# A change to a kernel

A Trainium2 kernel in raw Bass. Each change is traced through the code before it is run; then its result is given, and at the end why.

## The inputs

From the reference program:

~~~python
D_MODEL = 1024
BATCH = 1
SEQ = 512
DEPTH = 1
CONV_CH = D_MODEL
CONV_WIDTH = 31
N_HEADS = 16
HEAD_DIM = 64
ATTN_DIM = N_HEADS * HEAD_DIM
DILATION_GROUPS = ((128, 1), (512, 4), (2048, 16))
ATTN_BLOCK = 128
D_FF = 2816
FFN_CONV_WIDTH = 3
EPS = 1e-6
SPLITS = (2 * CONV_CH, 2 * CONV_CH + ATTN_DIM, 2 * CONV_CH + 2 * ATTN_DIM, 2 * CONV_CH + 3 * ATTN_DIM)
IN_COLS = 2 * CONV_CH + 3 * ATTN_DIM + 2 * D_MODEL
DEPTH_2 = 2
CHUNK = 64
Q_BLOCK = 128
N_MIXERS = 3
HEAD_DIM_2 = D_MODEL // N_HEADS
INNER = N_HEADS * HEAD_DIM_2
IDX_HEADS = 8
IDX_DIM = 64
TOPK_MAX = 256
DIFF_HEADS = N_HEADS // 2
DIFF_DIM = HEAD_DIM_2
ROPE_THETA = 10000.0
LN_EPS = 1e-5
RMS_EPS = 1e-5
ALPHA = (2.0 * DEPTH_2) ** 0.25
BETA = (8.0 * DEPTH_2) ** -0.25
A_IN = 4 * INNER + IDX_HEADS * IDX_DIM + IDX_HEADS + IDX_DIM
B_IN = 4 * INNER
C_IN = 4 * INNER
_drawn_inputs = setup_inputs
def setup_inputs(seed=0):
    out = dict(first_inputs(seed))
    for name, value in second_inputs(seed + 1).items():
        if name != "x":
            out[name + "_2"] = value
    return out
def setup_inputs(seed=0):
    import zlib
    import numpy as np
    out = dict(_drawn_inputs(seed))
    spreads = {}
    factors = {'gate_b': 8.0, 'conv_b': 3.847, 'q_norm_g': 3.914, 'k_norm_g': 3.407, 'ffn_conv_b': 3.867}
    for name, (base, spread) in spreads.items():
        noise = np.random.default_rng([zlib.crc32(name.encode()), seed]).standard_normal(out[name].shape)
        drawn = base * np.exp(spread * noise) if base else spread * noise
        out[name] = __import__('jax').numpy.asarray(drawn.astype(out[name].dtype))
    for name, factor in factors.items():
        out[name] = (out[name] * factor).astype(out[name].dtype)
    return out
~~~

## The kernel

This version passes the check below. Parts that the changes do not touch are left out, as marked.

~~~python
from contextlib import ExitStack
import concourse.bass as bass
import numpy as np
from concourse import mybir
ACT = mybir.ActivationFunctionType
ALU = mybir.AluOpType
AX = mybir.AxisListType
F32 = mybir.dt.float32
F32R = mybir.dt.float32r
S, D, KB, TB = 512, 1024, 8, 4
HEADS, HD = 16, 64
TAPS = 31
NF = 22
FPARTS = ((0, 8), (8, 16), (16, 22))
IDX = 8
EPS = 1e-6
LN_EPS = 1e-5
ALPHA = 4.0 ** 0.25
BIG = 1e30
MARK = -3e38
NHL = 8
NRAW = 3
NGB = 9
CONV_TAPS = (2, 3, 3, 4)
GATES = tuple(range(8, 16)) + tuple(range(8))
SUM1_AFTER = 6
FRONT = lambda va1, tiles: (tiles("q", 0) + va1[:4] + tiles("k", 0) + va1[4:] + tiles("q", 1) + tiles("g", 0)
                            + tiles("k", 1) + tiles("g", 1) + tiles("g", 2) + tiles("g", 3) + tiles("q", 2)[:1])
G_SLOT = [0] * 11 + [1] + [2, 2, 2, 1]
QK_SLOT = [2] * 11 + [1] + [0] * 4
TURN_US = 2.5
STACK_LOW = (0, -1)
TOPK_EACH = 4
SPLIT_MAX = 2
PQ0, PK0, PQ4, PK4 = 2, 4, 3, 5
SUM_ON_POOL = {"": (), "a": range(7), "b": range(7)}
B_SLOT = [3] * 10 + [2] * 6
LOAD_LATER = {"": 4, "a": 1, "b": 1}
SCORE_BANKS = {"": ((4, 2, 3), (4, 2, 3)), "a": ((2, 3, 4, 5), (2, 3, 4, 5)), "b": ((2, 3, 4, 5), (2, 3, 4, 5))}
TILE_BANKS = {"a": (0, 1, 7), "b": (0, 1, 7)}
VECS = [("gate_b", 16), ("conv_w", 8 * TAPS), ("conv_b", 8), ("conv_g", 8), ("g2", 8),
        ("fw", 3 * 2 * NF), ("fb", 2 * NF), ("qg", 1), ("kg", 1)]
VOFF = {}
_n = 0
for _name, _k in VECS:
    VOFF[_name] = _n
    _n += _k
NVEC = _n
OB = {3: 0, 2: 512, 0: 896, 1: 1024}
OT = {0: 0, 1: 512, 3: 896, 2: 1024}
UNITS = ((0, 512, (3,)), (512, 1024, (2, 0)), (1024, 1280, (1,)))
TUNITS = ((0, 512, (0,)), (512, 1024, (1, 3)), (1024, 1280, (2,)))
TOK = {"q0": ("w_in", 2048), "k0": ("w_in", 3072), "v0": ("w_in", 4096),
# ... lines 54 to 75 left out
FEAT = ("glug", "gluv", "gate", "ao", "co", "wo", "upv", "upg", "down0", "down1", "down2", "idx",
        "aq", "ak", "ag", "bq", "bk", "bg")
HALVES = lambda name, t: [(name, t, n) for n in range(2)]
def wide(name):
    return [(name, tb, k0, k0 + 4) for k0 in (0, 4) for tb in range(TB)]
def tall(name):
    return [(name, tb, 2 * k, 2 * k + 2) for tb in range(TB) for k in range(4)]
def pairwise(a, s, b, t):
    return [(a, s, 0), (b, t, 0), (a, s, 1), (b, t, 1)]
def weave_heads(h, chunks, prep=(), x="", heads=range(16)):
    n = len(chunks) // 2
    c, d = list(chunks[:n]), list(chunks[n:])
    S = [("S" + x, h, u) for u in range(3) if h in heads]
    T = [("T" + x, h - 1, u) for u in range(3) if h - 1 in heads]
    A = [("A" + x, h - 2) for _ in range(1) if h - 2 in heads]
    return S + list(prep[:1]) + c + A + T + list(prep[1:]) + d
def make_plan():
    p = [("q0", tb, kb, kb + 1) for kb in range(KB) for tb in range(TB)]
    k0, v0 = wide("k0"), [("v0", tb, a, b) for a, b in ((0, 4), (4, 6), (6, 8)) for tb in range(TB)]
# ... lines 95 to 159 left out
        at = 0
# ... lines 161 to 176 left out
PLAN = make_plan()
def tiles_in_order():
    seen = []
    for x in PLAN:
        key = (x[0],) if x[0] in TOK else x[:2] if x[0] in FEAT else None
        if key and key not in seen:
            seen.append(key)
    return seen
def units_of(key):
    if key[0] in TOK:
        name, c = TOK[key[0]]
        return [("tok", name, c, 2 * i, 2 * i + 2) for i in range(4)]
    name, c, k0, k1 = feat_source(*key)
    return [("feat", name, c, k0, k1)]
def weight_order():
    return [u for key in tiles_in_order() for u in units_of(key)]
# ... lines 193 to 222 left out
    def used_in(self, x):
        if x[0] in TOK:
            return self.of[x[:1]][x[2]:x[3]]
        if x[0] in FEAT:
            return self.of[x[:2]][x[2]:x[2] + 1]
        return []
W = Weights()
# ... lines 230 to 289 left out
BANK = banks_in_order()
TAPS_IN_ORDER = [(t, k) for p in range(4) for k in range(29, -1, -1) for t in (2 * p, 2 * p + 1)]
def conv_plan():
    end = PLAN.index(("sum", 1)) - 2
    first, second = PLAN.index(("q1", 0, 0, 4)), PLAN.index(("gate", GATES[0], 0))
    third = PLAN.index(("ao", 0, 0))
    at, n = {}, 0
# ... lines 297 to 304 left out
CONV_AT = conv_plan()
def square_plan():
    start, end, at = PLAN.index(("ao", 0, 0)), PLAN.index(("sum", 1)) - 1, {}
    done = {TAPS_IN_ORDER[n][0]: i for i in CONV_AT for n in CONV_AT[i] if TAPS_IN_ORDER[n][1] == 0}
    for t in range(8):
        i = max(done[t] + 1, start + t)
        while PLAN[i][0] not in FEAT and i < end:
            i += 1
        at.setdefault(min(i, end), []).append(t)
    return at
SQUARE_AT = square_plan()
def turn_plan():
    us = lambda x: 2.7 if x[0] in FEAT or x[0] in TOK else 0.4 if x[0][0] in "ST" else 1.1
    at = {}
    for i, x in enumerate(PLAN):
        if x[0] in ("aq", "ak") and x[2] == 1:
            j, t = i + 1, 0.0
            while t < TURN_US or (PLAN[j - 1][0] != "Sa" and ("Sa", 0, 0) in PLAN[:i]) or PLAN[j][0] == "Sa":
                t += us(PLAN[j])
                j += 1
            at[j] = 2 * x[1] + (x[0] == "ak")
    return at
TURN_AT = turn_plan()
HEADS_A = PLAN.index(("Sa", 0, 0))
TURN_SUM_AT = {i + int(n < 4): n for i, n in TURN_AT.items()}
TURN_HIGH_AT = {i + 1: n for i, n in TURN_SUM_AT.items()}
TURN_LOW_AT = {i + 2: n for i, n in TURN_SUM_AT.items()}
STACK_LOW_AT = {i + STACK_LOW[n > 3]: n for i, n in TURN_LOW_AT.items()}
def normal_plan():
    at = {}
    for i, x in enumerate(PLAN):
        if x[0] in ("S", "Sa") and x[2] == 2:
            at[i + 1 + (PLAN[i + 1][0] in FEAT)] = x[:2]
    return at
NORMAL_AT = normal_plan()
def split_plan():
    at, queue = {}, []
    for i, x in enumerate(PLAN):
        queue += [k + NHL for k in W.freed.get(i, ()) if k + NHL < W.n]
        n = SPLIT_MAX if x[0] in TOK or x[0] in FEAT or i + 1 == len(PLAN) else 0
        at[i], queue = queue[:n], queue[n:]
    assert not queue
    return at
SPLIT_AT = split_plan()
def load_plan():
    at, last, later = {}, 0, 1
    for i, x in enumerate(PLAN):
        if x[0] in ("S", "Sa", "Sb"):
            later = LOAD_LATER[x[0][1:]]
        elif x[0] not in FEAT and x[0][0] not in "STAP":
            later = 1
        last = max(last, i + later)
        at.setdefault(last, []).extend(SPLIT_AT[i])
    return at
LOAD_AT = load_plan()
def close_plan(x):
    at = {}
    for p in range(8):
        i = max(PLAN.index(("A" + x, 2 * p + 1)), PLAN.index((x + "g", p, 1)))
        at.setdefault(i, []).append(p)
    return at
CLOSE = {"a": close_plan("a"), "b": close_plan("b")}
closed_on_pool = lambda p: p < 7
CLOSE_HIGH = {x: {i + (3 if closed_on_pool(pairs[0]) else 1): pairs for i, pairs in CLOSE[x].items()} for x in CLOSE}
CLOSE_LOW = {x: {i + (4 if closed_on_pool(pairs[0]) else 2): pairs for i, pairs in CLOSE[x].items()} for x in CLOSE}
class Signal:
    def __init__(self, sem, by=1):
        self.sem, self.by, self.n, self.value = sem, by, 0, {}
    def tick(self, *steps):
        self.n += self.by
        for s in steps:
            self.value[s if isinstance(s, tuple) else (s,)] = self.n
        return self.sem, self.by
    def at(self, *step):
        return self.sem, self.value.get(step, -1)
class Waits:
    def __init__(self, e):
        self.e, self.reached = e, {}
    def wait_ge(self, sem, value):
        if self.reached.get(sem.name, 0) < value:
            self.reached[sem.name] = value
            self.e.wait_ge(sem, value)
class Walk:
    def step(self, *args, **kw):
        return self
# ... lines 390 to 392 left out
def build_two_blocks(nc, wst, xt, vecs, idn, bias, rope, ropek, ropef, lnt, scratch, out):
    ctx = ExitStack()
    def place(name, addr, cols, dt=F32):
        hold = nc.sbuf_tensor("below_" + name, [128, addr // 4], F32)
        if addr:
            hold.__enter__()
        own = nc.sbuf_tensor(name, [128, cols], dt)
        t = own.__enter__()
        own.__exit__(None, None, None)
        if addr:
            hold.__exit__(None, None, None)
        return t
    def signal(name, by=1):
        return Signal(ctx.enter_context(nc.semaphore(name)), by)
    ident = place("ident", 0, 128)
    strict = place("strict", 512, 128)
    ones = place("ones", 1024, 128)
    vec = place("vec", 1536, NVEC)
    SM = 1536 + 4 * NVEC + 32 - (4 * NVEC) % 32
    small = place("small", SM, 256)
    RB = SM + 1024
# ... lines 414 to 420 left out
    XA = A2 + 2048 * NHL
    xh, xl = place("xh", XA, 4096, F32R), place("xl", XA + 16384, 4096, F32R)
    AT = XA + 32768
    fresh = [place(f"fresh{i}", AT + 14336 * i, 512, F32R) for i in range(2)]
    stacks = [place(f"stack{i}", AT + 2048 + 2048 * i, 512, F32R) for i in range(6)]
    PTA = AT + 16384
    pth, ptl = place("pth", PTA, 1280, F32R), place("ptl", PTA + 5120, 1280, F32R)
    PA = PTA + 10240
    pbuf = [place(f"p{i}", PA + 5120 * i, 1280) for i in range(2)]
    UA = PA + 10240
    utab = [place(f"u{i}", UA + 2048 * i, 512) for i in range(2)]
    R = UA + 5120
    END = 212832
    tmp = [place(f"tmp{i}", END - 2048 * (i + 1), 512) for i in range(2)]
    tmpr = [place(f"tmpr{i}", END - 2048 * (i + 1), 512, F32R) for i in range(2)]
    banks = [ctx.enter_context(nc.psum_tensor(f"bank{i}", [128, 512], F32)) for i in range(8)]
    def parts(h, l):
        return [(h[:, 512 * kb:512 * kb + 512], l[:, 512 * kb:512 * kb + 512]) for kb in range(KB)]
    def qkv_tensors(tag, base):
        return {"q": place("q" + tag, base, 2048), "k": place("k" + tag, base + 8192, 2048),
                "v": place("v" + tag, base + 16384, 4096, F32R)}
    XS = parts(xh, xl)
# ... lines 443 to 446 left out
    G = [qkv_tensors("0", R)] * 2
    ofull = place("ofull", R + 32768, 4096)
    nsq = [ofull[:, 512 * i:512 * i + 512] for i in (6, 7)]
    WB = 2176
    cbuf = [place(f"cbuf{i}", R + 49152 + WB * i, 30 + S) for i in range(8)]
    gb = [place(f"gb{i}", R + 66560 + 2048 * i, 512) for i in range(7)] + tmp
    oh, ol = place("oh", R, 4096, F32R), place("ol", R + 16384, 4096, F32R)
    OS = parts(oh, ol)
# ... lines 455 to 459 left out
    AS = parts(acth, actl)
    x1 = place("x1", R, 4096)
    mh, ml = place("mh", R + 16384, 4096, F32R), place("ml", R + 49152, 4096, F32R)
    MS = parts(mh, ml)
# ... lines 464 to 466 left out
    NU, NA = 3, 9
# ... lines 468 to 486 left out
    ob = [place(f"ob{p}", R + 16384 + 2048 * p, 512) for p in range(8)]
    ogh, ogl = place("ogh", R, 4096, F32R), place("ogl", R + 16384, 4096, F32R)
    OG = parts(ogh, ogl)
    ropf = place("ropf", R + 43008, 1024)
    turn = [(sgb[7], ob[7]), (place("turn0", RB, 512), place("turn1", R + 47104, 512))]
    turnr = [place("turnr0", R + 30720, 512, F32R), place("turnr1", R + 47104, 512, F32R)]
    halves = {"Pq": fresh, "Pk": tmpr, "aq": [fresh[0], turnr[0]], "ak": [tmpr[1], turnr[1]],
              "bq": [fresh[0], place("rbr", RB, 512, F32R)], "bk": tmpr}
    lnw = [place(f"lnw{i}", AT, 2048) for i in range(2)]
    rows = [[place(f"rows{n}{i}", AT + 8192 + 4096 * i, 1024) for i in range(TB)] for n in range(2)]
    second = place("second", 1024, 512)
    stick = [pbuf[0], mtab]
    part = [pbuf[1], place("part1", R + 43008, 1280)]
    def col(name, i=0):
        return vec[:, VOFF[name] + i:VOFF[name] + i + 1]
    def sm(c, n=4):
        return small[:, c:c + n]
    RT, RT2, RC, VAR = 16, 20, 24, 28
    NHALF, QGS = small[:, 0:8], small[:, 32:33]
    NEG, DEN, REC = small[:, 40:48], small[:, 48:56], small[:, 56:64]
    STAT = [small[:, 64 + 24 * i:88 + 24 * i] for i in range(4)]
    HGB, WI = small[:, 160:176], small[:, 176:208]
    A64, B64 = slice(0, 64), slice(64, 128)
    heads8 = lambda ap: ap.rearrange("p (h x) -> p h x", h=8)
    def v_parts(V, tb):
        v = heads8(V[:, 1024 * tb:1024 * tb + 1024])
        return v[:, :, 0:64], v[:, :, 64:128]
    PJ = signal("s_projection_done")
    PH = signal("s_heads_done")
    WHI = signal("s_weight_hi")
    WLO = signal("s_weight_lo_vector")
    WLP = signal("s_weight_lo_pool")
    AC = signal("s_scalar_done")
    DV = signal("s_vector_done")
    PL = signal("s_pool_done")
    LX = [signal(f"s_x{kb}", 16) for kb in range(KB)]
    LW = [signal(f"s_raw{i}", 16) for i in range(NRAW)]
    LFIRST = [signal(f"s_first{i}", 16) for i in range(2)]
    LVEC, LID, LSTRICT = signal("s_vec", 16), signal("s_id", 16), signal("s_strict", 16)
    LU = [signal(f"s_u{i}", 16) for i in range(2)]
    LX1 = [signal(f"s_x1{kb}", 16) for kb in range(KB)]
    STACK = {(k, s, r): signal(f"s_stack_{k}{s}{r}", 16) for k in "qk" for s in range(2) for r in range(2)}
    LQI = [signal(f"s_qi{p}", 16) for p in range(4)]
    TURN = [signal(f"s_turn{i}", 16) for i in range(2)]
    PARK = [signal(f"s_park{t}", 16) for t in range(8)]
    LROPK, LROPT, LROPF = signal("s_ropk", 16), signal("s_ropt", 16), signal("s_ropf", 16)
    LROW = [[signal(f"s_row{n}{i}", 16) for i in range(TB)] for n in range(2)]
    LGB = [signal(f"s_gb{n}", 16) for n in range(2)]
    SX3 = [signal(f"s_x3{i}", 16) for i in range(TB)]
    SOUT = [[signal(f"s_out{i}{j}", 16) for j in range(2)] for i in range(TB)]
    every = ([PJ, PH, WHI, WLO, WLP, AC, DV, PL, LVEC, LID, LSTRICT, LROPK, LROPT, LROPF] + LX + LW + LFIRST + LU + LX1
             + list(STACK.values()) + LQI + TURN + PARK + sum(LROW, []) + LGB + SX3 + sum(SOUT, []))
    alone = range(W.of["glug", 0][0], W.of["co", 0][0])
    scaled_on_act = [("S", h) for h in range(1, 8)]
    conv_bank = lambda t: banks[(5, 7)[t % 2]]
    first_xn = ("glug", 0, 0), ("glug", 0, 1)
    on_pool = lambda k: k in alone or k >= W.of["va1",][0] or k % 3 == 2
    lo_of = lambda k: (WLP if on_pool(k) else WLO).at(k)
    def head_out(name, h):
        o = ofull[:, 512 * (h // 2):512 * (h // 2) + 512] if len(name) == 1 else ob[h // 2]
        return o[64 * (h % 2):64 * (h % 2) + 64, :]
    sum_of = lambda x, h: (PL if h // 2 in SUM_ON_POOL[x] else DV).at("o" + x, h)
    def tensor_program(e):
        w = Waits(e)
        held = {}
        def feat(x, xs, bank):
            name, t, n = x
            k = W.of[x[:2]][n]
            nk, g = feat_source(name, t)[3] - feat_source(name, t)[2], 4 * n
            cnt = W.cols[k] // 128
# ... lines 557 to 579 left out
        def free(b):
            for sem, value in held.get(b, ()):
                w.wait_ge(sem, value)
        def scores(stack, h, u, bank, strictly=False):
            r = h % 2
            a, z, bs = UNITS[u]
            for b in bs:
                n = 128 * (b + 1)
                o = bank[:, OB[b] - a:OB[b] - a + n]
                q = slice(128 * b, 128 * b + 128)
                e.matmul(o, stack[r][:, q], stack[2 + r][:, 0:n], start=True, stop=False)
                m = e.matmul(o, stack[r][:, q], stack[4 + r][:, 0:n], start=False, stop=not strictly)
                if strictly:
                    m = e.matmul(o[:, 128 * b:128 * b + 128], ident_r[:, :], strict_r[:, :], start=False, stop=True)
            return m
        def turned(P, u, bank):
            a, z, js = TUNITS[u]
            for j in js:
                for b in range(j, 4):
                    o = OT[j] - a + 128 * (b - j)
                    m = e.transpose(bank[:, o:o + 128], P[:, OB[b] + 128 * j:OB[b] + 128 * j + 128], ident[:, :])
            return m
        def applied(V, hv):
            for j in range(4):
                n = 512 - 128 * j
                v = V[:, (8 * j + hv) * 128:(8 * j + hv) * 128 + 128]
                e.matmul(banks[6][:, 128 * j:512], v, pth[:, OT[j]:OT[j] + n], start=j == 0, stop=False)
                m = e.matmul(banks[6][:, 128 * j:512], v, ptl[:, OT[j]:OT[j] + n], start=False, stop=j == 3)
            return m
        for step, x in enumerate(PLAN):
            name = x[0]
            freed = W.freed.get(step, ())
            if name in TOK:
                _, tb, k0, k1 = x
                b = BANK[x[:2]]
                if name == "q0":
                    kb = k0
                    if kb == 0 and tb == 0:
                        w.wait_ge(*AC.at("xh", 0))
# ... lines 619 to 678 left out
            elif name == "sum":
# ... lines 680 to 682 left out
                free(b)
                w.wait_ge(*PL.at("const"))
                w.wait_ge(*DV.at("acc", which))
                for tb in range(TB):
# ... lines 687 to 689 left out
            elif name == "spread":
                which = x[1]
                b = BANK["sum", which]
                w.wait_ge(*DV.at("diag", which))
                e.matmul(banks[b][:, :], ones[:, :], (diag, cdiag, diag2)[which][:, :], start=True, stop=True).then_inc(*PH.tick(x))
                held[b] = [AC.at("bc", which)]
            elif name in ("Pq", "Pk"):
# ... lines 697 to 789 left out
    def scalar_program(e):
        w = Waits(e)
        def hi_piece(k):
            u, c, n = W.unit[k], W.col[k], W.cols[k]
            if u == 0:
                w.wait_ge(*LFIRST[k].at(0))
            else:
                w.wait_ge(*LW[u % NRAW].at(u))
            if k >= NHL:
                w.wait_ge(*PJ.at("used", k - NHL))
            e.activation(whi[k % NHL][:, 0:n], raw[u % NRAW][:, c:c + n], ACT.Copy).then_inc(*WHI.tick(k))
        def hi_pair(src, scale, dst, c=slice(0, S)):
            return e.activation(dst[:, c], src[:, c], ACT.Copy, scale=scale)
        for kb in range(KB):
# ... lines 804 to 817 left out
        def conv_start(t):
            w.wait_ge(*DV.at("glu", t))
            if t > 1:
                w.wait_ge(*AC.at("conv", t - 2))
            e.activation(conv_bank(t)[:, :], cbuf[t][:, 30:542], ACT.Identity, scale=col("conv_w", TAPS * t + 30),
                         bias=col("conv_b", t)).then_inc(*AC.tick(("conv0", t)))
        def conv_out(t, n):
            w.wait_ge(*DV.at("tap", n))
            e.activation(cbuf[t][:, 30:542], conv_bank(t)[:, :], ACT.Copy).then_inc(*AC.tick(("conv", t)))
        def conv_square(t):
            w.wait_ge(*AC.at("conv", t))
            if t > 2:
                w.wait_ge(*DV.at("cadd", t - 2))
            if t == 0:
                w.wait_ge(*PH.at("A", 15))
            e.activation((cacc if t == 0 else csq[t % 2])[:, :], cbuf[t][:, 30:542], ACT.Square).then_inc(*AC.tick(("csq", t)))
        def normalised_x(kb):
            w.wait_ge(*DV.at("xn", kb))
            w.wait_ge(*PJ.at("used", W.of["v0",][kb]))
            e.activation(XS[kb][0], xr[kb][:, 0:S], ACT.Copy).then_inc(*AC.tick(("xnh", kb)))
        def ffn_centre(f, j):
            ch = NF * j + f
            w.wait_ge(*DV.at("out", ("upv", "upg")[j], f))
            if f >= NU:
                w.wait_ge(*DV.at("al", f - NU))
            e.activation(cb[f % NU][j][:, :], ub[f % NU][j][:, 2:514], ACT.Identity, scale=col("fw", 3 * ch + 2),
                         bias=col("fb", ch)).then_inc(*AC.tick(("fc", f, j)))
        for step, x in enumerate(PLAN):
# ... lines 846 to 869 left out
            elif name in FEAT and W.of[x[:2]][-1] in W.used_in(x):
# ... lines 871 to 885 left out
                elif name == "co":
                    w.wait_ge(*DV.at("mixed", t))
                    if t == 0:
                        w.wait_ge(*PJ.at("ao", 7))
                    e.activation(MS[t][0], gb[(8 + t) % NGB][:, :], ACT.Copy, scale=0.5).then_inc(*AC.tick(("msh", t)))
                elif name == "wo":
                    w.wait_ge(*DV.at("out", "wo", t))
                    xt_ = x1[:, 512 * t:512 * t + 512]
                    if t == 0:
                        w.wait_ge(*PJ.at("co", 7))
                    e.activation(XS[t][0], xt_, ACT.Copy, scale=col("g2", t)).then_inc(*AC.tick(("x1h", t)))
                    if t > 2:
                        w.wait_ge(*DV.at("sqa2", t - 2))
# ... lines 899 to 902 left out
                elif name == "down2":
                    w.wait_ge(*DV.at("out", name, t))
                    w.wait_ge(*PJ.at("upg", NF - 1))
                    e.activation(XS[t][0], x1[:, 512 * t:512 * t + 512], ACT.Copy).then_inc(*AC.tick(("x2h", t)))
                    if t == 0:
                        w.wait_ge(*LID.at(0))
                        w.wait_ge(*LSTRICT.at(0))
                        e.activation(ident_r[:, :], ident[:, :], ACT.Copy)
                        e.activation(strict_r[:, :], strict[:, :], ACT.Copy).then_inc(*AC.tick(("strict",)))
                elif name == "idx":
                    w.wait_ge(*PJ.at("idx", 0))
                    e.activation(kswap[64:96, :], src[64:96, :], ACT.Copy).then_inc(*AC.tick(("wi",)))
                    w.wait_ge(*DV.at("ka"))
                    e.activation(ki_hl[0][A64, :], ka[A64, :], ACT.Copy).then_inc(*AC.tick(("kih", 0)))
                    e.activation(ki_hl[0][B64, :], ka[A64, :], ACT.Copy).then_inc(*AC.tick(("kih", 1)))
                elif name in ("aq", "ak"):
                    n = 2 * t + (name == "ak")
# ... lines 920 to 926 left out
                    else:
                        w.wait_ge(*DV.at("qis", 3))
                    e.activation(f[:, :], src[:, :], ACT.Copy).then_inc(*AC.tick(("turn", n)))
                elif name in ("ag", "bg"):
                    w.wait_ge(*PJ.at(name, t))
# ... lines 932 to 947 left out
            elif name == "spread":
                which = x[1]
                w.wait_ge(*PH.at(*x))
                if which == 1:
                    w.wait_ge(*PH.at("A", 15))
                e.activation((rstd_bc, rc_bc, rstd_bc)[which][:, :], banks[BANK["sum", which]][:, :], ACT.Copy).then_inc(
                    *AC.tick(("bc", which)))
                if which == 2:
                    ffn_centre(0, 0)
                if which == 1:
                    for t in range(8):
# ... lines 959 to 962 left out
                        if t == 0:
                            w.wait_ge(*DV.at("osl", 7))
                        e.activation(AS[t][0], c, ACT.Copy).then_inc(*AC.tick(("ash", t)))
            elif name in ("Pq", "Pk"):
                p = x[1]
# ... lines 968 to 992 left out
            elif name[0] == "T":
                h, u = x[1:]
                a, z, js = TUNITS[u]
                w.wait_ge(*PH.at(*x))
                e.activation(pth[:, a:z], banks[BANK[x]][:, 0:z - a], ACT.Copy).then_inc(*AC.tick(("pth" + name[1:], h, u)))
            elif name[0] == "A":
                h = x[1]
                w.wait_ge(*PH.at(*x))
                if h // 2 in SUM_ON_POOL[name[1:]]:
                    if h >= 2 and h % 2 == 0:
                        w.wait_ge(*sum_of(name[1:], h - 1))
                    e.activation(second[64 * (h % 2):64 * (h % 2) + 64, :], banks[6][B64, :], ACT.Copy)
                    e.activation(head_out(name, h), banks[6][A64, :], ACT.Copy).then_inc(*AC.tick(("half" + name[1:], h)))
                else:
                    e.activation(head_out(name, h), banks[6][B64, :], ACT.Copy).then_inc(*AC.tick(("half" + name[1:], h)))
            elif name == "park":
                t = x[1]
                w.wait_ge(*PH.at(*x))
                if t >= 2:
                    w.wait_ge(*PARK[t - 2].at(0))
                e.activation(parked[t % 2][:, :], banks[BANK[x]][:, :], ACT.Copy).then_inc(*AC.tick(("park", t)))
            elif name == "Qi":
                p = x[1]
# ... lines 1016 to 1029 left out
            elif name == "X":
                tb = x[1]
                for j in range(2):
                    hi = xh[:, 2048 * j:2048 * j + 2048].rearrange("p (k x) -> p k x", k=4)[:, :, 128 * tb:128 * tb + 128]
                    src = banks[BANK[f"oa{j}", tb]][:, :].rearrange("p (k x) -> p k x", k=4)
                    w.wait_ge(*PH.at("X", tb, j))
                    e.activation(hi, src, ACT.Copy).then_inc(*AC.tick(("x3h", tb, j)))
            for n in CONV_AT.get(step, ()):
                t, k = TAPS_IN_ORDER[n]
# ... lines 1039 to 1047 left out
            if NORMAL_AT.get(step) in scaled_on_act:
# ... lines 1049 to 1051 left out
                for b in (3, 2, 0, 1):
                    P = pbuf[h % 2][:, OB[b]:OB[b] + 128 * (b + 1)]
                    i = e.activation(P, P, ACT.Copy, scale=REC[:, m + b:m + b + 1])
                i.then_inc(*AC.tick(("p" + y, h)))
            if PLAN[step - 1][0] == "upg" and PLAN[step - 1][2] == 1:
# ... lines 1057 to 1063 left out
                if f >= NA:
                    w.wait_ge(*PJ.at("down0" if f < 17 else "down1", 7))
                e.activation(ah[f % NA][:, :], v[:, :], ACT.Copy).then_inc(*AC.tick(("ah", f)))
            if step in TURN_HIGH_AT:
                n = TURN_HIGH_AT[step]
                p, k = n // 2, n % 2
                w.wait_ge(*DV.at("turned", n))
                if p > 0:
                    w.wait_ge(*STACK["qk"[k], (p - 1) % 2, 1].at("a", p - 1))
                hi_pair(turn[n % 2][0], 1.0 if k else -HD ** -0.5, halves[("aq", "ak")[k]][0]).then_inc(*AC.tick((("aq", "ak")[k] + "h", p)))
            if name == "A" and x[1] >= 12:
                h = x[1]
                if h == 12:
                    w.wait_ge(*PH.at("Pk", 7))
                for p in (2 * h - 24, 2 * h - 23):
                    w.wait_ge(*DV.at("o", 2 * p + 1))
                    e.activation(OS[p][0], ofull[:, 512 * p:512 * p + 512], ACT.Copy).then_inc(*AC.tick(("osh", p)))
            for y in "ab":
                for p in CLOSE_HIGH[y].get(step, ()):
                    w.wait_ge(*(PL if closed_on_pool(p) else DV).at("closed" + y, p))
                    e.activation(OG[p][0], ob[p][:, :], ACT.Copy, scale=0.5 if y == "a" else 1.0).then_inc(*AC.tick(("ogh" + y, p)))
            for k in SPLIT_AT[step]:
                hi_piece(k)
    def vector_program(e):
        w = Waits(e)
        def lo_piece(k):
            u, c, n = W.unit[k], W.col[k], W.cols[k]
            w.wait_ge(*WHI.at(k))
            e.tensor_tensor(wlo[k % NHL][:, 0:n], raw[u % NRAW][:, c:c + n], whi[k % NHL][:, 0:n].bitcast(F32),
                            ALU.subtract).then_inc(*WLO.tick(k))
        def lo_pieces(step):
            for k in SPLIT_AT.get(step, ()):
                if not on_pool(k):
                    lo_piece(k)
        def lo_part(dst, src, hi, scale=None):
            if scale is None:
                return e.tensor_tensor(dst, src, hi.bitcast(F32), ALU.subtract)
            return e.scalar_tensor_tensor(out=dst, in0=src, scalar=scale, in1=hi.bitcast(F32), op0=ALU.mult, op1=ALU.subtract)
        def mean_square(bank, which):
            w.wait_ge(*PH.at("sum", which))
            e.tensor_scalar(sm(VAR), bank[:, 0:2 * TB:2], 1.0 / D, EPS, op0=ALU.mult, op1=ALU.add).then_inc(*DV.tick(("var", which)))
        def diagonal(which):
            w.wait_ge(*PL.at("rstd", which))
            w.wait_ge(*LID.at(0))
            rt, dst = sm((RT, RC, RC)[which]), (diag, cdiag, diag2)[which]
            for tb in range(TB):
                m = e.tensor_scalar(dst[:, 128 * tb:128 * tb + 128], ident[:, :], rt[:, tb:tb + 1], None, op0=ALU.mult)
            m.then_inc(*DV.tick(("diag", which)))
        def head_sums(name, tb):
            n = tb + 4 * (name[0] == "k")
            w.wait_ge(*AC.at("nsq", name, tb))
            e.tensor_reduce(STAT[n % 4][:, 0:8], heads8(nsq[n % 2]), AX.X, ALU.add).then_inc(
                *DV.tick(("qsum", name[1], n)))
        def head_means(name, tb):
            n = tb + 4 * (name[0] == "k")
            st = STAT[n % 4]
            w.wait_ge(*DV.at("qsum", name[1], n))
            if name[1] == "0":
                w.wait_ge(*DV.at("rt2"))
            e.tensor_scalar(st[:, 8:16], st[:, 0:8], small[:, RT2 + tb:RT2 + tb + 1] if name[1] == "0" else 1.0 / HD, EPS,
                            op0=ALU.mult, op1=ALU.add).then_inc(*DV.tick(("qmean", name, tb)))
        def head_scale(name, tb):
            n = tb + 4 * (name[0] == "k")
# ... lines 1127 to 1137 left out
        def normalise(x, h):
            P, m = pbuf[h % 2], 4 * (h % 2)
            w.wait_ge(*AC.at("exp" + x, h, 1))
            e.reciprocal(REC[:, m:m + 4], DEN[:, m:m + 4]).then_inc(*DV.tick(("rec" + x, h)))
            if ("S" + x, h) in scaled_on_act:
                return
            w.wait_ge(*DV.at("rec" + x, h))
            for b in (3, 2, 0, 1):
                y = P[:, OB[b]:OB[b] + 128 * (b + 1)]
                n = e.tensor_scalar(y, y, REC[:, m + b:m + b + 1], 1.0, op0=ALU.mult, op1=ALU.mult)
            n.then_inc(*DV.tick(("p" + x, h)))
        def conv_tap(n):
            t, k = TAPS_IN_ORDER[n]
            if k == 29:
                w.wait_ge(*AC.at("conv0", t))
                w.wait_ge(*PL.at("pad"))
            else:
                w.wait_ge(*DV.at("tap", n - 2))
            acc = conv_bank(t)[:, :]
            e.scalar_tensor_tensor(out=acc, in0=cbuf[t][:, k:k + 512], scalar=col("conv_w", TAPS * t + k), in1=acc,
                                   op0=ALU.mult, op1=ALU.add).then_inc(*DV.tick(("tap", n)))
        def conv_add(t):
            w.wait_ge(*AC.at("csq", t))
            if t > 1:
                w.wait_ge(*DV.at("cadd", t - 1))
            e.tensor_tensor(cacc[:, :], cacc[:, :], csq[t % 2][:, :], ALU.add).then_inc(
                *DV.tick(("cadd", t), *([("acc", 1)] if t == 7 else [])))
        def normalise_x(kb):
            w.wait_ge(*AC.at("bc", 0))
            w.wait_ge(*DV.at("acc", 0))
            e.scalar_tensor_tensor(out=xr[kb][:, 0:S], in0=xr[kb][:, 0:S], scalar=xr[kb][:, S:S + 1], in1=rstd_bc[:, :],
                                   op0=ALU.mult, op1=ALU.mult).then_inc(*DV.tick(("xn", kb)))
        def ffn_taps(f, j):
            u, c, ch = ub[f % NU][j], cb[f % NU][j], NF * j + f
            w.wait_ge(*AC.at("fc", f, j))
            w.wait_ge(*PL.at("upad"))
            e.scalar_tensor_tensor(out=c[:, :], in0=u[:, 1:513], scalar=col("fw", 3 * ch + 1), in1=c[:, :],
                                   op0=ALU.mult, op1=ALU.add).then_inc(*DV.tick(("ftap1", f, j)))
            w.wait_ge(*DV.at("ftap1", f, j))
            e.scalar_tensor_tensor(out=c[:, :], in0=u[:, 0:512], scalar=col("fw", 3 * ch), in1=c[:, :],
                                   op0=ALU.mult, op1=ALU.add).then_inc(*DV.tick(("ftap", f, j)))
        def ffn_product(f):
            v, g = cb[f % NU]
            w.wait_ge(*AC.at("silu", f))
            w.wait_ge(*DV.at("ftap", f, 0))
            e.tensor_tensor(v[:, :], v[:, :], g[:, :], ALU.mult).then_inc(*DV.tick(("act", f)))
            w.wait_ge(*AC.at("ah", f))
            lo_part(al[f % NA][:, :], v[:, :], ah[f % NA][:, :]).then_inc(*DV.tick(("al", f)))
# ... lines 1186 to 1200 left out
        def rotate(n):
            g = turn[n % 2][1]
            w.wait_ge(*TURN[n % 2].at(n))
            w.wait_ge(*LROPF.at(0))
            e.tensor_tensor(g[:, :], g[:, :], ropf[:, 512:1024], ALU.mult).then_inc(*DV.tick(("rotated", n)))
        def rotate_sum(n):
            f, g = turn[n % 2]
            w.wait_ge(*PL.at("rotated", n))
            w.wait_ge(*DV.at("rotated", n))
            e.tensor_tensor(f[:, :], f[:, :], g[:, :], ALU.add).then_inc(*DV.tick(("turned", n)))
        def layer_norm(layer, tb):
            s, row, gb = STAT[tb], rows[layer][tb], lnw[layer]
            w.wait_ge(*DV.at("stat", layer, tb, 1))
            e.bn_aggr(out=s[:, 12:14], in_=s[:, 0:12].rearrange("p (a x) -> p a x", a=2)).then_inc(*DV.tick(("aggr", layer, tb)))
            w.wait_ge(*DV.at("aggr", layer, tb))
            e.tensor_scalar(s[:, 14:15], s[:, 13:14], 1.0, LN_EPS, op0=ALU.mult, op1=ALU.add).then_inc(*DV.tick(("lnvar", layer, tb)))
            w.wait_ge(*LGB[layer].at(0))
            for j in range(2):
                y = row[:, 512 * j:512 * j + 512]
                e.scalar_tensor_tensor(out=y, in0=y, scalar=s[:, 12:13], in1=gb[:, 512 * j:512 * j + 512],
                                       op0=ALU.subtract, op1=ALU.mult).then_inc(*DV.tick(("centred", layer, tb, j)))
            w.wait_ge(*PL.at("lnpow", layer, tb))
            for j in range(2):
                y = row[:, 512 * j:512 * j + 512]
                w.wait_ge(*DV.at("centred", layer, tb, j))
                e.scalar_tensor_tensor(out=y, in0=y, scalar=s[:, 15:16], in1=gb[:, 1024 + 512 * j:1536 + 512 * j],
                                       op0=ALU.mult, op1=ALU.add).then_inc(*DV.tick((f"ln{layer}", tb, j)))
        for kb in range(KB):
            if kb == 1:
                w.wait_ge(*LVEC.at(0))
                e.tensor_scalar(QGS, col("qg"), -HD ** -0.5, None, op0=ALU.mult)
                conv_w = vec[:, VOFF["conv_w"]:VOFF["conv_w"] + 8 * TAPS]
                e.tensor_scalar(conv_w, conv_w, 0.5, None, op0=ALU.mult)
                e.tensor_scalar(HGB, vec[:, VOFF["gate_b"]:VOFF["gate_b"] + 16], 0.5, None, op0=ALU.mult).then_inc(
                    *DV.tick(("qgs",), ("hgb",)))
            w.wait_ge(*AC.at("xh", kb))
            lo_part(XS[kb][1], xr[kb][:, 0:S], XS[kb][0], xr[kb][:, S:S + 1]).then_inc(*DV.tick(("xl", kb)))
            for k in ((kb,) if kb < 2 else (2 * kb - 2, 2 * kb - 1) if kb < 5 else ()):
                if not on_pool(k):
                    lo_piece(k)
            if kb > 1:
                w.wait_ge(*AC.at("sq", kb - 1))
                if kb > 2:
                    w.wait_ge(*DV.at("sqa", kb - 2))
                e.tensor_tensor(sacc[:, :], sacc[:, :], sq[(kb - 1) % 2][:, :], ALU.add).then_inc(*DV.tick(("sqa", kb - 1)))
        w.wait_ge(*AC.at("sq", 7))
        w.wait_ge(*DV.at("sqa", 6))
        e.tensor_tensor(sacc[:, :], sacc[:, :], sq[1][:, :], ALU.add).then_inc(*DV.tick(("sqa", 7), ("acc", 0)))
        last_index = max(i for i, x in enumerate(PLAN) if x[0] == "I")
        TOPK_AT = {}
# ... lines 1251 to 1257 left out
        for step, x in enumerate(PLAN):
# ... lines 1259 to 1265 left out
            if name == "qi" and ended:
# ... lines 1267 to 1275 left out
                w.wait_ge(*DV.at("rope", tb))
                e.tensor_tensor(d, d, m, ALU.add).then_inc(*DV.tick(("qis", tb)))
            elif name in ("oa0", "oa1", "ob0", "ob1") and ended:
                layer, c, tb = "ab".index(name[1]), int(name[2]), x[1]
                half = rows[layer][tb][:, 512 * c:512 * c + 512]
                w.wait_ge(*LROW[layer][tb].at(0))
                e.scalar_tensor_tensor(out=half, in0=half, scalar=ALPHA, in1=src[:, :], op0=ALU.mult, op1=ALU.add).then_inc(
                    *DV.tick(("row", name, tb)))
                w.wait_ge(*DV.at("row", name, tb))
# ... lines 1285 to 1287 left out
            elif name == "gluv" and ended:
# ... lines 1289 to 1291 left out
                e.scalar_tensor_tensor(out=cbuf[t][:, 30:542], in0=gb[t % 2][:, :], scalar=1.0, in1=src[:, :],
                                       op0=ALU.add, op1=ALU.mult).then_inc(*DV.tick(("glu", t)))
            elif name == "ao" and ended:
                t = x[1]
                w.wait_ge(*AC.at("gate", 8 + t))
                e.scalar_tensor_tensor(out=mixb[:, 512 * t:512 * t + 512], in0=gb[t % NGB][:, :], scalar=1.0, in1=src[:, :],
                                       op0=ALU.add, op1=ALU.mult).then_inc(*DV.tick(("out", name, t)))
            elif name == "co" and ended:
                t = x[1]
                mt = gb[(8 + t) % NGB][:, :]
                w.wait_ge(*AC.at("gate", t))
                e.scalar_tensor_tensor(out=mt, in0=mt, scalar=1.0, in1=src[:, :],
                                       op0=ALU.add, op1=ALU.mult).then_inc(*DV.tick(("out", name, t)))
                w.wait_ge(*DV.at("out", name, t))
                e.tensor_tensor(mt, mt, mixb[:, 512 * t:512 * t + 512], ALU.add).then_inc(*DV.tick(("mixed", t)))
            elif (name == "wo" or name[:4] == "down") and ended:
                t = x[1]
# ... lines 1309 to 1311 left out
                else:
                    w.wait_ge(*DV.at("out", {"0": "wo", "1": "down0", "2": "down1"}[name[4]], t))
                e.tensor_tensor(y, src[:, :], y, ALU.add).then_inc(*DV.tick(("out", name, t)))
            elif name in ("upv", "upg") and ended:
                f = x[1]
# ... lines 1317 to 1319 left out
            elif name == "idx" and ended:
# ... lines 1321 to 1324 left out
                w.wait_ge(*DV.at("kr2"))
                e.tensor_tensor(ka[A64, :], ka[A64, :], kswap[A64, :], ALU.add).then_inc(*DV.tick(("ka",)))
            elif name == "wi":
                w.wait_ge(*PH.at(*x))
# ... lines 1329 to 1342 left out
            elif name in ("S", "Sa"):
# ... lines 1344 to 1348 left out
                for b in UNITS[u][2]:
# ... lines 1350 to 1356 left out
                    e.tensor_tensor_reduce(pbuf[h % 2][:, OB[b]:OB[b] + n], bank[:, OB[b] - a:OB[b] - a + n], table, 1.0, 3e38,
                                           ALU.add, ALU.min, NEG[:, m:m + 1]).then_inc(*DV.tick(("low" + name[1:], h, b)))
            if name != "ob1":
                lo_pieces(step - 1)
# ... lines 1361 to 1480 left out
            elif name[0] == "A" and x[1] // 2 not in SUM_ON_POOL[name[1:]]:
                h = x[1]
                y = head_out(name, h)
                w.wait_ge(*AC.at("half" + name[1:], h))
                e.tensor_tensor(y, banks[6][A64, :], y, ALU.add).then_inc(*DV.tick(("o" + name[1:], h)))
            if x[:2] == ("v0", 3):
                for kb in range(x[2], x[3]):
                    w.wait_ge(*AC.at("xnh", kb))
                    lo_part(XS[kb][1], xr[kb][:, 0:S], XS[kb][0]).then_inc(*DV.tick(("xnl", kb)))
            if PLAN[step - 1][0] == "Sb":
                h, u = PLAN[step - 1][1:]
                T, P = stick[h % 2], part[h % 2]
# ... lines 1493 to 1519 left out
            if x == ("A", 15):
                for p in range(8):
                    w.wait_ge(*AC.at("osh", p))
                    lo_part(OS[p][1], ofull[:, 512 * p:512 * p + 512], OS[p][0]).then_inc(*DV.tick(("osl", p)))
            for t in SQUARE_AT.get(step, ()):
                if t > 0:
                    conv_add(t)
            for y in "ab":
                for p in CLOSE_LOW[y].get(step, ()):
                    w.wait_ge(*AC.at("ogh" + y, p))
                    lo_part(OG[p][1], ob[p][:, :], OG[p][0], 0.5 if y == "a" else None).then_inc(*DV.tick(("og" + y, p)))
                for p in CLOSE[y].get(step, ()):
                    if not closed_on_pool(p):
                        w.wait_ge(*sum_of(y, 2 * p + 1))
                        w.wait_ge(*DV.at("out", y + "g", p))
                        e.tensor_tensor(ob[p][:, :], ob[p][:, :], sgb[p][:, :], ALU.mult).then_inc(*DV.tick(("closed" + y, p)))
    def pool_program(e):
        w = Waits(e)
        def lo_piece(k):
            u, c, n = W.unit[k], W.col[k], W.cols[k]
            w.wait_ge(*WHI.at(k))
            e.tensor_tensor(wlo[k % NHL][:, 0:n], raw[u % NRAW][:, c:c + n], whi[k % NHL][:, 0:n].bitcast(F32),
                            ALU.subtract).then_inc(*WLP.tick(k))
        def power(dst, src, half):
            return e.tensor_tensor(dst, src, half, ALU.pow)
        e.memset(ones[:, :], 1.0)
        e.memset(small[:, 0:16], -0.5).then_inc(*PL.tick(("const",)))
        w.wait_ge(*PL.at("const"))
        for k in range(NHL):
            if on_pool(k):
                lo_piece(k)
        for step, x in enumerate(PLAN):
# ... lines 1552 to 1589 left out
                w.wait_ge(*DV.at("score", 3 * x[1] + 3 - b))
                e.memset(wt[b][0:64, 128 * b + 64:128 * b + 128], -BIG).then_inc(*PL.tick(("edge", b)))
            elif name in ("oa1", "ob1") and x[3] == KB:
                layer, tb = "ab".index(name[1]), x[1]
                s = STAT[tb]
                w.wait_ge(*DV.at("lnvar", layer, tb))
                power(s[:, 15:16], s[:, 14:15], small[:, 0:1]).then_inc(*PL.tick(("lnpow", layer, tb)))
            elif name[0] == "A" and x[1] % 2 and x[1] // 2 in SUM_ON_POOL[name[1:]]:
                h = x[1]
                y = ob[h // 2][:, :]
                w.wait_ge(*AC.at("half" + name[1:], h))
                e.tensor_tensor(y, y, second[:, :], ALU.add).then_inc(*PL.tick(("o" + name[1:], h)))
            if step in TURN_AT:
                n = TURN_AT[step]
                f = turn[n % 2][0]
                w.wait_ge(*TURN[n % 2].at(n))
                w.wait_ge(*LROPF.at(0))
                e.tensor_tensor(f[:, :], f[:, :], ropf[:, 0:512], ALU.mult).then_inc(*PL.tick(("rotated", n)))
            for y in "ab":
                for p in CLOSE[y].get(step, ()):
                    if closed_on_pool(p):
                        w.wait_ge(*sum_of(y, 2 * p + 1))
                        w.wait_ge(*DV.at("out", y + "g", p))
                        e.tensor_tensor(ob[p][:, :], ob[p][:, :], sgb[p][:, :], ALU.mult).then_inc(*PL.tick(("closed" + y, p)))
    def sync_program(e):
        w = Waits(e)
        def weights(u):
            if u < len(W.size) and u > 0:
                n = W.size[u]
                e.dma_start(raw[u % NRAW][:, 0:n], wst[u, :, 0:n]).then_inc(*LW[u % NRAW].tick(u))
        def weights_after(k):
            u = W.unit[k]
            if W.last[u] == k and u + NRAW < len(W.size):
                for j in range(k + 1):
                    if W.unit[j] == u:
                        w.wait_ge(*lo_of(j))
                weights(u + NRAW)
        def stack_free(tag, p, r):
            if tag == "":
                if p > 0:
                    w.wait_ge(*PH.at("S", 2 * p - 2 + r, 2))
            elif p > 1:
                w.wait_ge(*PH.at("S" + tag, 2 * p - 4 + r, 2))
        def table(h):
            e.dma_start(utab[h % 2][:, :], bias[h]).then_inc(*LU[h % 2].tick(h))
        def copied(pair, dst, to, src, at, sem, key, c=slice(0, S)):
            e.dma_start(pair[dst][to, c].bitcast(F32), src[at, c].bitcast(F32)).then_inc(*sem.tick(key))
        def upper_q(tag, ev, p, pair, slot, r):
            own = (A64, B64)[r]
            w.wait_ge(*AC.at(ev + "qh", p))
            stack_free(tag, p, r)
            copied(pair, r, own, halves[ev + "q"][0], own, STACK["q", slot, r], (tag, p))
        def lower_q(tag, ev, p, pair, slot, r):
            own, other = (A64, B64)[r], (B64, A64)[r]
            w.wait_ge(*DV.at(ev + "ql", p))
            copied(pair, r, other, halves[ev + "q"][1], own, STACK["q", slot, r], (tag, p))
        def upper_k(tag, ev, p, pair, slot, r):
            own = (A64, B64)[r]
            w.wait_ge(*AC.at(ev + "kh", p))
            stack_free(tag, p, r)
            for to in (A64, B64):
                copied(pair, 2 + r, to, halves[ev + "k"][0], own, STACK["k", slot, r], (tag, p))
        def lower_k(tag, ev, p, pair, slot, r):
            own = (A64, B64)[r]
            w.wait_ge(*DV.at(ev + "kl", p))
            for to in (A64, B64):
                copied(pair, 4 + r, to, halves[ev + "k"][1], own, STACK["k", slot, r], (tag, p))
        def stack_q(*which):
            upper_q(*which)
            lower_q(*which)
        def stack_k(*which):
            upper_k(*which)
            lower_k(*which)
        for kb in range(KB):
            e.dma_start(xr[kb][:, :], xt[kb]).then_inc(*LX[kb].tick(0))
            if kb < 2:
                e.dma_start(raw[0][:, 512 * kb:512 * kb + 512], wst[0, :, 512 * kb:512 * kb + 512]).then_inc(*LFIRST[kb].tick(0))
            if kb == 1:
                e.dma_start(vec[:, :], vecs[:, :]).then_inc(*LVEC.tick(0))
            if kb in (2, 4):
                weights(kb // 2)
        e.dma_start(ident[:, :], idn[:, 0:128]).then_inc(*LID.tick(0))
        e.dma_start(strict[:, :], idn[:, 128:256]).then_inc(*LSTRICT.tick(0))
        for k in range(NHL):
            weights_after(k)
        table(0)
        table(1)
# ... lines 1677 to 1782 left out
        def _(e):
            tensor_program(e)
        @block.scalar
        def _(e):
            scalar_program(e)
        @block.vector
        def _(e):
            vector_program(e)
        @block.gpsimd
        def _(e):
            pool_program(e)
        @block.sync
        def _(e):
            sync_program(e)
def lay_out(inputs):
# ... lines 1798 to 1813 left out
    def cols(v, n):
        return v.reshape(n, 128).T
    vecs = np.concatenate([
# ... lines 1817 to 1821 left out
        np.tile(a["q_norm_g"][0], 2)[:, None], np.tile(a["k_norm_g"][0], 2)[:, None]], axis=1)
# ... lines 1823 to 1839 left out
    ropef = np.concatenate([np.tile(C.T, (2, 1)), np.tile(Sn.T, (2, 1))], axis=1)
    return {"wst": wst, "xt": xt, "vecs": np.ascontiguousarray(vecs), "idn": idn, "bias": bias,
            "lnt": lnt, "rope": np.ascontiguousarray(rope), "ropek": ropek, "ropef": np.ascontiguousarray(ropef)}
def kernel(**inputs):
    import concourse.bacc as _bacc
    from concourse import mybir as _mybir
    from concourse.bass_utils import run_bass_kernel_spmd as _run
    arrays = lay_out(inputs)
    nc = _bacc.Bacc("TRN2", target_bir_lowering=False, num_devices=1)
    args = {n: nc.dram_tensor(n, v.shape, _mybir.dt.from_np(v.dtype), kind="ExternalInput").ap() for n, v in arrays.items()}
    out = nc.dram_tensor("out_t", (TB, 128, D), F32, kind="ExternalOutput").ap()
    scratch = nc.dram_tensor("scratch", (TB, 128, D), F32, kind="Internal").ap()
    build_two_blocks(nc, scratch=scratch, out=out, **args)
    r = _run(nc, [arrays], core_ids=[0])
    return r.results[0]["out_t"].reshape(1, S, D)
~~~

## The check

Each version is built for the chip and then run in the instruction-level simulator with its race detector on. The run must end, and the outputs must be finite and agree with the reference within bounds. A version can fail by a data race, a semaphore race, a deadlock, NaN or inf, wrong values, a read of memory that it has not written, or a refusal by the build. The simulator fills memory that was never written with NaN and refuses most reads of bytes that still belong to an earlier tile. The race detector takes semaphore waits and drains, with what follows from them, as order. Queue order serves between TensorE's matmuls and transposes, except in the row-tile case below; on another engine it does not order a compute instruction's write after an earlier compute instruction's read, whatever the distance. It also counts as data races, when nothing orders them, two engines on one PSUM bank and 32-partition quadrant, reads included; two matmuls from different row tiles of one tiling mode into one bank and quadrant; and two Pool instructions in which different Q7 cores both read or both write the same 16 partitions, the cores being counted from each operand's start partition. A wait on an engine's compute instruction covers its earlier compute instructions. Most reads of SBUF or PSUM bytes last written under another tensor's name are refused, padding included.

## Change 1, to the kernel above

~~~diff
--- before.py
+++ after.py
@@ -33,7 +33,7 @@
 TOPK_EACH = 4
 SPLIT_MAX = 2
 PQ0, PK0, PQ4, PK4 = 2, 4, 3, 5
-SUM_ON_POOL = {"": (), "a": range(7), "b": range(7)}
+SUM_ON_POOL = {"": range(4, 8), "a": range(7), "b": range(7)}
 B_SLOT = [3] * 10 + [2] * 6
 LOAD_LATER = {"": 4, "a": 1, "b": 1}
 SCORE_BANKS = {"": ((4, 2, 3), (4, 2, 3)), "a": ((2, 3, 4, 5), (2, 3, 4, 5)), "b": ((2, 3, 4, 5), (2, 3, 4, 5))}
@@ -494,7 +494,7 @@
               "bq": [fresh[0], place("rbr", RB, 512, F32R)], "bk": tmpr}
     lnw = [place(f"lnw{i}", AT, 2048) for i in range(2)]
     rows = [[place(f"rows{n}{i}", AT + 8192 + 4096 * i, 1024) for i in range(TB)] for n in range(2)]
-    second = place("second", 1024, 512)
+    second = {"": place("second0", RB, 512), "a": place("seconda", 1024, 512), "b": place("secondb", 1024, 512)}
     stick = [pbuf[0], mtab]
     part = [pbuf[1], place("part1", R + 43008, 1280)]
     def col(name, i=0):
@@ -542,9 +542,10 @@
     first_xn = ("glug", 0, 0), ("glug", 0, 1)
     on_pool = lambda k: k in alone or k >= W.of["va1",][0] or k % 3 == 2
     lo_of = lambda k: (WLP if on_pool(k) else WLO).at(k)
+    def pair_out(name, p):
+        return ofull[:, 512 * p:512 * p + 512] if len(name) == 1 else ob[p][:, :]
     def head_out(name, h):
-        o = ofull[:, 512 * (h // 2):512 * (h // 2) + 512] if len(name) == 1 else ob[h // 2]
-        return o[64 * (h % 2):64 * (h % 2) + 64, :]
+        return pair_out(name, h // 2)[64 * (h % 2):64 * (h % 2) + 64, :]
     sum_of = lambda x, h: (PL if h // 2 in SUM_ON_POOL[x] else DV).at("o" + x, h)
     def tensor_program(e):
         w = Waits(e)
@@ -999,9 +1000,9 @@
                 h = x[1]
                 w.wait_ge(*PH.at(*x))
                 if h // 2 in SUM_ON_POOL[name[1:]]:
-                    if h >= 2 and h % 2 == 0:
+                    if h % 2 == 0 and h // 2 - 1 in SUM_ON_POOL[name[1:]]:
                         w.wait_ge(*sum_of(name[1:], h - 1))
-                    e.activation(second[64 * (h % 2):64 * (h % 2) + 64, :], banks[6][B64, :], ACT.Copy)
+                    e.activation(second[name[1:]][64 * (h % 2):64 * (h % 2) + 64, :], banks[6][B64, :], ACT.Copy)
                     e.activation(head_out(name, h), banks[6][A64, :], ACT.Copy).then_inc(*AC.tick(("half" + name[1:], h)))
                 else:
                     e.activation(head_out(name, h), banks[6][B64, :], ACT.Copy).then_inc(*AC.tick(("half" + name[1:], h)))
@@ -1076,7 +1077,7 @@
                 if h == 12:
                     w.wait_ge(*PH.at("Pk", 7))
                 for p in (2 * h - 24, 2 * h - 23):
-                    w.wait_ge(*DV.at("o", 2 * p + 1))
+                    w.wait_ge(*sum_of("", 2 * p + 1))
                     e.activation(OS[p][0], ofull[:, 512 * p:512 * p + 512], ACT.Copy).then_inc(*AC.tick(("osh", p)))
             for y in "ab":
                 for p in CLOSE_HIGH[y].get(step, ()):
@@ -1596,9 +1597,9 @@
                 power(s[:, 15:16], s[:, 14:15], small[:, 0:1]).then_inc(*PL.tick(("lnpow", layer, tb)))
             elif name[0] == "A" and x[1] % 2 and x[1] // 2 in SUM_ON_POOL[name[1:]]:
                 h = x[1]
-                y = ob[h // 2][:, :]
+                y = pair_out(name, h // 2)
                 w.wait_ge(*AC.at("half" + name[1:], h))
-                e.tensor_tensor(y, y, second[:, :], ALU.add).then_inc(*PL.tick(("o" + name[1:], h)))
+                e.tensor_tensor(y, y, second[name[1:]][:, :], ALU.add).then_inc(*PL.tick(("o" + name[1:], h)))
             if step in TURN_AT:
                 n = TURN_AT[step]
                 f = turn[n % 2][0]
~~~

### Trace

1. The hunks, in order.
   - `SUM_ON_POOL[""]` goes from `()` to `range(4, 8)`: heads 8 to 15 of the first attention move to the Pool sum.
   - `second` becomes three tensors. `second0` is at `RB`, and `seconda` and `secondb` are at byte 1024, each 512 fp32 columns (2048 bytes).
   - `pair_out` is new, and `head_out` is rebuilt on it.
   - The scalar "A" branch has a new guard on its wait and writes `second[name[1:]]`.
   - The `osh` wait becomes `sum_of("", 2 * p + 1)`.
   - The Pool "A" branch uses `pair_out` and `second[name[1:]]`.

2. Which branch does each head take? Heads 0 to 7 have pairs 0 to 3, outside the range. They keep the Vector sum: `elif name[0] == "A" and x[1] // 2 not in SUM_ON_POOL[name[1:]]`. Heads 8 to 15 leave that branch. With it go, for each of those heads, the Vector's `w.wait_ge(*AC.at("half" + name[1:], h))`, its read of bank 6 and its tick `("o", h)`. Later Vector work that leaned on that wait is taken up in step 7.

3. `second0` at `RB`: who owns those bytes? The printed owners at `RB` are `turn0` and `rbr`, both of later blocks. The lines after `RB = SM + 1024` are left out, so an earlier owner cannot be read. The name suggests `rstd_bc`, but that stays unproved. For the new name itself, head 8 writes partitions 0:64 and head 9 writes 64:128, both on ScalarE. Pool reads all 128 only after `AC.at("half", 9)`, which covers both writes. No byte is read unwritten under this name.

4. Reuse of `second0`. Head 8 has `h // 2 - 1` = 3, not in the range, so there is no wait, and none is needed for a first use. Head 10 waits for `sum_of("", 9)`, which is Pool's `("o", 9)`, before overwriting. Heads 12 and 14 wait for 11 and 13. For "a" and "b", head 0 gives -1, not in `range(7)`; head 2 gives 0 and waits for head 1; head 12 gives 5 and waits for head 11. Nothing is lost against the old `h >= 2` test.

5. Operands. Pool's `tensor_tensor(y, y, second[...])` has all operands in SBUF, with `y` a [128, 512] slice of `ofull`; both halves come from ScalarE, ordered by `half`. The Trainium skill says GpSimd cannot touch PSUM, and no operand here is PSUM. ScalarE reads bank 6 on both partition halves and writes SBUF. TensorE's wait before refilling bank 6 lies in left-out lines, so whether it follows `SUM_ON_POOL[""]` cannot be settled.

6. The `osh` loop. At A12, p = 0, 1 wait for Vector `("o", 1)` and `("o", 3)`. At A13, p = 2, 3 wait for `("o", 5)` and `("o", 7)`. At A14, p = 4, 5 wait for Pool's 9 and 11. At A15, p = 6, 7 wait for Pool's 13 and 15. ScalarE ticks `("half", 15)` earlier in that same step, so Pool can proceed and ScalarE resumes. Could Pool be stuck on a weight piece whose hi part comes at the end of ScalarE's step? `split_plan` gives n = 0 for an A step that is not the last of the plan, so no piece is due there. No cycle shows.

7. The Vector at A15 after the removal. It now skips its sum and, on the printed lines, reaches:
   `if x == ("A", 15):` ... `w.wait_ge(*AC.at("osh", p))`, then `lo_part(OS[p][1], ...)`.
   Which bytes does this write? `ol = place("ol", R + 16384, 4096, F32R)`, and the value tensor of G is `place("v" + tag, base + 16384, 4096, F32R)` with base `R`. The two coincide exactly. `osl` p writes columns 512p to 512p + 511 of the value bytes.

8. Which value columns does a head read? `applied` takes `V[:, (8 * j + hv) * 128 : +128]` for j = 0 to 3. There are eight heads per group and `G` is the same tensor twice, so head 15 uses hv = 7. Its columns are 896:1024, 1920:2048, 2944:3072 and 3968:4096. These fall into `osl` p = 1, 3, 5 and 7.

9. Is `osl` 1 ordered after TensorE's A15? Its wait is `("osh", 1)`, ticked by ScalarE at step A12, after `PH.at("A", 12)` and Vector `("o", 3)`. That says nothing of A13, A14 or A15. `osl` 3 waits for an `osh` issued at A13, and `osl` 5 for one issued at A14. Only `osl` 6 and 7 come after ScalarE's A15 work.

10. What closed it before? The Vector's own sum for head 15 stood immediately ahead: its wait for `("half", 15)` came after ScalarE's wait for `PH.at("A", 15)`. Every `osl` write was thereby after the last read of the values. That wait went with the branch.

11. Does anything else supply the order? Projection tiles planned before A15 can make the Vector wait on `PJ`, which covers TensorE only up to those tiles, so at most A14. Convolution taps wait on `("conv0", t)`, `pad` and earlier taps. The ScalarE wait for `PH.at("A", 15)` in `conv_square(0)` belongs to the later `ao` steps. ScalarE's A15 wait reaches the Vector only through `osh` 6 and 7, which follow `osl` 1, 3 and 5. Some Vector lines are left out, but those printed between the A branch and this block give no order.

12. Could the order hold in the other direction, A15 waiting for `osl`? That would be wrong anyway, since head 15 needs its values intact. So TensorE's read and the Vector's write are unordered. Queue position in two different engines gives nothing: by the Trainium skill, engines run independently and are ordered only through semaphores.

13. Weighing. The new scratch buffer's reuse and the Pool sum close on their waits. Two left-out places stay open: the earlier owner at `RB` and the bank 6 release. The certain fault is the lost Vector wait. The low parts of pairs 1, 3 and 5 are written over value columns that head 15 may still be reading. The race detector should report this whatever the timing; stale or foreign values would be a consequence only if the Vector ran ahead. The forecast is a data race in SBUF between TensorE's A15 reads and the Vector's `osl` writes.

Verdict before the run: it fails with a data race (chance of passing: 7 in 100).

### Result

The version failed with a data race.

~~~text
RaceCondition: Single-core race (core 0)
WRITE(ol) without proper synchronization with prior op READ(v0) which is PE instruction #1643, but this WRITE is only synchronized with PE instructions through #1629.
Prior Instruction I-1986 :  PE Matmult out=[dt.float32@bank6_set:[[512, 128], [1, 512]]] in=[dt.float32r@ptl_set:[[1280, 128], [1, 512]], dt.float32r@v0_set+896:[[4096, 128], [1, 128]]] start_tensor_calc=False stop_tensor_calc=False tile_size=(128, 128) tile_position=(0, 0) 
Current Instruction I-11924 : DVE TensorTensor out=[dt.float32r@ol_set+512:[[4096, 128], [1, 512]]] in=[dt.float32@ofull_set+512:[[4096, 128], [1, 512]], dt.float32@oh_set+512:[[4096, 128], [1, 512]]] op=AluOpType.subtract  update:S[s_vector_done]++1
~~~

## Trying a fix

Steps 7 to 10 found it: `ol_set+512` is `osl` 1, `v0_set+896` is head 15's value columns at j = 0, and the Vector is ordered only through PE #1629, not #1643. Waiting for `("half", 15)` before the loop restores the lost order for every p.

~~~diff
--- before.py
+++ after.py
@@ -1520,4 +1520,5 @@
                 rotate_sum(TURN_SUM_AT[step])
             if x == ("A", 15):
+                w.wait_ge(*AC.at("half", 15))
                 for p in range(8):
                     w.wait_ge(*AC.at("osh", p))
~~~

ScalarE ticks `("half", 15)` after waiting for `PH.at("A", 15)`, so all value reads precede every `osl` write. That tick needs Pool's sum of head 13 but no `osl`, so no cycle appears. The remaining risk is an owner of the bytes at `RB` or a later wait in left-out lines that still expects a Vector sum. The bank 6 refills ran before the reported write without a message, which makes that release likely sound. Chance of passing: 85 in 100.

The patched version passed the check.

The run confirms the added wait and shows no cycle; no chip ran it. The patch cures the fault and keeps all of change 1. It gives up the overlap of `osl` 0, 2 and 4 with A15, whose columns belong to heads that `PH.at("A", 12)` already covers. "restores the lost order for every p" is too wide: p = 6 and 7 were ordered by their `osh`.

## Why change 1 failed

A write over aliased bytes must wait for a signal that follows another engine's last read of the old contents. That rests on the code and the race detector's rule. Before change 1, the Vector's own sum for head 15 waited for `("half", 15)` just ahead of the block, and so protected every `osl` write. The Trainium skill says unsynchronised concurrent access to one memory is a real hazard, so a chip could give head 15 overwritten values, depending on timing (not run).

The trace in hindsight. The forecast was right. Steps 7 to 10 decided it, and they hold.

Step 3 guessed `rstd_bc` at `RB`, and step 5 left the bank 6 release open; both rest on left-out lines. The patched version keeps `second0` at `RB` and the Pool sums of heads 8 to 15, and it passed. Neither place therefore fails this check, though who owned `RB` earlier stays unprinted.

Step 11 also met left-out Vector lines. The message's limit at #1629 settles that none of them ordered this write after the read.

To carry over. When work moves to another engine, list the waits that leave the old engine's queue and check which later writes there, such as into aliased buffers, relied on them to follow another engine's last read.
